# A change to a kernel

A Trainium2 kernel in raw Bass for eight cores. Each change is traced through the code before it is run; then its result is given, and at the end why.

## The inputs

From the reference program:

~~~python
D_MODEL = 1024
BATCH = 1
SEQ = 1024
DEPTH = 1
HEAD_DIM = 64
N_Q_HEADS = 8
N_KV_HEADS = 2
Q_PER_KV = N_Q_HEADS // N_KV_HEADS
ATTN_WIDTH = N_Q_HEADS * HEAD_DIM
KV_WIDTH = N_KV_HEADS * HEAD_DIM
WINDOW = 128
BLOCK = 128
N_BUCKETS = 32
MAX_DISTANCE = 128
CONV_WIDTH = D_MODEL - ATTN_WIDTH
CONV_GROUPS = 8
CONV_K = 3
IN_PROJ_WIDTH = ATTN_WIDTH + 2 * KV_WIDTH + 3 * CONV_WIDTH
D_FF = -(-8 * D_MODEL // (3 * 256)) * 256
N_MOD = 6
EPS = 1e-6
NEG_INF = -1e30
kernel_name = "hymba_swa_sink_shortconv_adaln_block"
_drawn_inputs = setup_inputs
def setup_inputs(seed: int = 0) -> dict:
    key = jax.random.key(seed)
    ks = jax.random.split(key, 20)
    f32 = jnp.float32
    n = lambda k, shape, scale: (jax.random.normal(k, shape, f32) * scale)
    return {
        "x": n(ks[0], (BATCH, SEQ, D_MODEL), 1.0),
        "c": n(ks[1], (BATCH, D_MODEL), 1.0),
        "rel_bias": n(ks[2], (N_BUCKETS, N_Q_HEADS), 0.5),
        "w_ada": n(ks[3], (DEPTH, D_MODEL, N_MOD * D_MODEL), D_MODEL ** -0.5),
        "b_ada": n(ks[4], (DEPTH, N_MOD * D_MODEL), 0.01),
        "g_norm1": 1.0 + n(ks[5], (DEPTH, D_MODEL), 0.02),
        "w_in": n(ks[6], (DEPTH, D_MODEL, IN_PROJ_WIDTH), D_MODEL ** -0.5),
        "sinks": n(ks[7], (DEPTH, N_Q_HEADS), 1.0),
        "conv_w": n(ks[8], (DEPTH, CONV_K, CONV_WIDTH), CONV_K ** -0.5),
        "g_attn_out": 1.0 + n(ks[9], (DEPTH, ATTN_WIDTH), 0.02),
        "g_conv_out": 1.0 + n(ks[10], (DEPTH, CONV_WIDTH), 0.02),
        "w_out": n(ks[11], (DEPTH, D_MODEL, D_MODEL), D_MODEL ** -0.5),
        "g_norm2": 1.0 + n(ks[12], (DEPTH, D_MODEL), 0.02),
        "w_gu": n(ks[13], (DEPTH, D_MODEL, 2 * D_FF), D_MODEL ** -0.5),
        "w_down": n(ks[14], (DEPTH, D_FF, D_MODEL), D_FF ** -0.5),
        "g_final": 1.0 + n(ks[15], (D_MODEL,), 0.02),
    }
def setup_inputs(seed=0):
    import zlib
    import numpy as np
    out = dict(_drawn_inputs(seed))
    spreads = {}
    factors = {'b_ada': 3.245,
     'g_norm1': 3.761,
     'sinks': 29.827,
     'g_attn_out': 69.672,
     'g_conv_out': 68.246,
     'g_norm2': 14.32,
     'g_final': 21.585}
    for name, (base, spread) in spreads.items():
        noise = np.random.default_rng([zlib.crc32(name.encode()), seed]).standard_normal(out[name].shape)
        drawn = base * np.exp(spread * noise) if base else spread * noise
        out[name] = __import__('jax').numpy.asarray(drawn.astype(out[name].dtype))
    for name, factor in factors.items():
        out[name] = (out[name] * factor).astype(out[name].dtype)
    return out
~~~

## The kernel

This version passes the check below. Parts that the changes do not touch are left out, as marked.

~~~python
from contextlib import ExitStack
import concourse.bass as bass
from concourse import mybir
CORES = 8
P = 128
SEQ = 1024
D = 1024
HEAD = 64
HQ = 8
HKV = 2
G = HQ // HKV
ATTN = HQ * HEAD
KVW = HKV * HEAD
CONV = D - ATTN
TAPS = 3
HALO = TAPS - 1
FF = 2816
# ... lines 18 to 21 left out
MASKED = -1e30
KC = D // P
HALF = 512
CC = CONV // P
AC = ATTN // P
FC = FF // P
FG = FF // (2 * P)
# ... lines 29 to 31 left out
V_COND, V_GN1, V_GN2 = 0, KC, 2 * KC
V_GATTN = 3 * KC
V_GCONV = V_GATTN + AC
V_TAPS = V_GCONV + CC
V_BIAS = V_TAPS + TAPS * CC
V_SINK = V_BIAS + 4 * KC
V_THERE = V_SINK + HQ
# ... lines 39 to 53 stand in the diff
C_WO = [AT["wo", half] for half in range(2)]
# ... lines 55 to 62 stand in the diff
PT = 2
PG = KC // PT
PLAIN = 2
PIECES = [(AT["gu", n], q * PARTS[AT["gu", n]] // PG, PT * q, PT) for n in range(FG) for q in range(PG)]
DOWN_FIRST = len(PIECES)
# ... lines 68 to 74 left out
        _at += _w
DOWN_HALF = sum(piece[0] == 0 for piece in DOWN_PIECES)
# ... lines 77 to 90 stand in the diff
        def sb(name, shape, dt=F32, stack=ctx):
            return stack.enter_context(nc.sbuf_tensor(name, shape, dt))
        def sem(name):
# ... lines 94 to 106 stand in the diff
        inv = sb("inv", [P, 6])
        root = sb("root", [P, 6])
# ... lines 109 to 120 left out
        with ExitStack() as fa:
# ... lines 122 to 134 left out
            conv = sb("conv", [P, CC, P], F32, fa)
            sq = sb("sq", [P, KC, P], F32, fa)
# ... lines 137 to 145 left out
        def flat(ap):
            return ap.rearrange("p a b -> p (a b)")
# ... lines 148 to 151 left out
        diag = flat(mT[0:HQ])[:, 0:DIAGS]
        diag_dram = nc.dram_tensor("diag_dram", (HQ, DIAGS), F32, kind="Internal").ap()
# ... lines 154 to 166 stand in the diff
            out_done out_attn_done group_copied x1_made x1_inv x1_squared x1_scaled x1_turned x1T_copied h2_hi h2_lo
            w_hi w_lo piece_done silu_done hid_made hid_turned act_hi act_lo act_copied
            down_done x2_scaled x2_begun x2_made x2_squared x2_gained y_inv y_made y_made_v stored""".split()
        S = {n: sem(n) for n in names}
# ... lines 171 to 176 stand in the diff
        block = ctx.enter_context(nc.Block())
        @block.sync
        def _(sp):
# ... lines 180 to 185 stand in the diff
            def wait_slot(n):
                m = n - SLOTS
                if m == -1:
                    sp.wait_ge(S["diag_made"], 1)
                elif m >= 0 and ORDER[m][0] in ("gu", "wd"):
                    sp.wait_ge(S["w_lo"], sum(piece[0] <= m for piece in PIECES))
                elif m >= 0:
                    kind, *which = ORDER[m]
                    if kind == "kv":
                        sp.wait_ge(S["kv_done"], 1)
                    elif kind == "q":
                        sp.wait_ge(S["q_done"], 1)
                    elif kind == "conv":
# ... lines 199 to 213 stand in the diff
                    sp.dma_start(diag_dram, diag).then_inc(S["diag_stored"], 16)
                elif n == C_Q:
                    sp.wait_ge(S["diag_stored"], 16)
# ... lines 217 to 227 stand in the diff
                    for part, w in enumerate(tiles):
                        load(n, w_down[half][:, (first + at) * HALF:(first + at + w) * HALF], w * HALF, part, at * HALF)
                        at += w
                    continue
                elif kind in ("kv", "q"):
                    src = {"kv": w_kv, "q": w_q}[kind]
                else:
                    src = {"conv": w_conv, "wo": w_out, "gu": w_gu}[kind][which[0]]
# ... lines 236 to 238 left out
            for half in range(2):
                sp.wait_ge(S[("y_made", "y_made_v")[half]], 1)
                sp.dma_start(out[:, half * HALF:(half + 1) * HALF], x2g[:, half * HALF:(half + 1) * HALF]).then_inc(S["stored"], 16)
            sp.wait_ge(S["stored"], 32)
        @block.gpsimd
        def _(pool):
# ... lines 245 to 247 left out
            pool.drain()
# ... lines 249 to 267 stand in the diff
                                   pattern=[[0, HQ], [-1, P]], channel_multiplier=-1)
# ... lines 269 to 291 stand in the diff
            pool.wait_ge(S["x2_squared"], 1)
# ... lines 293 to 311 stand in the diff
                             accum_out=sumsq[:, t:t + 1]).then_inc(S["x_summed"], 1)
            a.drain()
# ... lines 314 to 327 stand in the diff
                             bias=mod[:, 0, 0, k:k + 1]).then_inc(S["h_made"], 1)
            a.wait_ge(S["mod_made"], 1)
            for k in range(4):
                make_h(k)
# ... lines 332 to 339 stand in the diff
                r = slice(kv * HEAD, (kv + 1) * HEAD)
                a.activation(kz[r, kv, :], ps[r, B_KV, 0:TOK], ACT.Copy)
            a.activation(vtok[:].rearrange("p t n -> p (t n)"), ps[:, B_KV, TOK:2 * TOK], ACT.Copy).then_inc(S["kv_copied"], 1)
            a.wait_ge(S["q_done"], 1)
            a.activation(qT[:].rearrange("p j n -> p (j n)"), ps[:, B_Q, :], ACT.Copy).then_inc(S["q_copied"], 1)
            def exps(kv):
                a.wait_ge(S["max_ready"], kv + 1)
# ... lines 347 to 355 left out
            def copy_c(i):
# ... lines 357 to 359 left out
                a.activation(gate_c[:, i % 2, :], ps[:, B_CONV[i % 2], 0:TC], ACT.Copy).then_inc(S["c_copied"], 1)
            def copy_pT(kv):
                a.wait_ge(S["probs_turned"], kv + 1)
                b = B_PROBS[kv]
                a.activation(pT[:, kv].rearrange("p c g q -> p (c g q)"), ps[:, b:b + 2, :].rearrange("p c n -> p (c n)"),
                             ACT.Copy).then_inc(S["pT_copied"], 1)
            def square_conv(i):
# ... lines 367 to 373 stand in the diff
            normalise(0)
# ... lines 375 to 383 left out
            a.activation(sq[:, 0:AC, :].rearrange("p j n -> p (j n)"), ps[:, B_ATTN, :], ACT.Square).then_inc(S["attn_squared"], 1)
            for j in range(AC):
# ... lines 386 to 392 stand in the diff
                a.wait_ge(S[summed], 1)
                a.activation(sumsq[:, 4 + n:5 + n], ps[:, B_RMS[n], 0:1], ACT.Copy).then_inc(S["group_copied"], 1)
# ... lines 395 to 401 stand in the diff
                a.activation(x1T[:, 4 * half:4 * half + 4, :].rearrange("p k n -> p (k n)"), x1[:, half * HALF:(half + 1) * HALF], ACT.Square,
                             accum_out=sumsq[:, 2 + half:3 + half]).then_inc(S["x1_squared"], 1)
            a.drain()
# ... lines 405 to 419 left out
            def high(p):
                chunk, part, first, tiles = PIECES[p]
# ... lines 422 to 440 left out
            for n in range(FG):
                for q in range(2 if n == 0 else 0, PG):
                    high(PG * n + q)
                if n >= 1:
# ... lines 445 to 450 stand in the diff
            act_high(FG - 2)
            high(DOWN_FIRST + 2)
            high(DOWN_FIRST + 3)
            a.wait_ge(S["hid_turned"], FG)
            a.activation(act_last[:].rearrange("p k n -> p (k n)"), ps[:, B_HID[(FG - 1) % 2], 0:2 * P], ACT.Copy).then_inc(S["act_copied"], 1)
            act_high(FG - 1)
            def square_x2(n):
# ... lines 458 to 462 left out
                a.activation(flat(ps[:, B_GU[0]:B_GU[1] + 1, :])[:, c_], x2g[:, c_], ACT.Square,
# ... lines 464 to 472 stand in the diff
            square_x2(2)
            a.drain()
# ... lines 475 to 478 left out
            a.activation(x2g[:, 0:HALF], x2g[:, 0:HALF], ACT.Copy, scale=inv[:, 3:4]).then_inc(S["y_made"], 1)
        @block.vector
        def _(v):
            def inv_sqrt(n, dst, src, width, part, done=None):
# ... lines 483 to 486 left out
                v.drain()
                v.scalar_tensor_tensor(w, g, m4, g, ALU.mult, ALU.mult)
                v.drain()
                ins = v.scalar_tensor_tensor(dst, w, 3.0, g, ALU.add, ALU.mult)
# ... lines 491 to 496 stand in the diff
            for t in range(2):
# ... lines 498 to 542 stand in the diff
            for k in range(KC - 2, KC):
                v.tensor_scalar(hT[:, k, :], xT[:, k, :], mod[:, 0, 1, k:k + 1], mod[:, 0, 0, k:k + 1], ALU.mult, ALU.add).then_inc(S["h_made_v"], 1)
            v.wait_ge(S["bias_masked"], 1)
            v.tensor_scalar(bias[:, :, P:TOK], bias[:, :, P:TOK], col[:, V_THERE + 1:V_THERE + 2], None, ALU.add)
            v.drain()
# ... lines 548 to 565 left out
            def gated_conv(i):
                bank, uu, yy = ps[:, B_CONV[i % 2], :], u[:, i % 2, :], y[:, i % 2, :]
# ... lines 568 to 574 left out
                for j in range(1, TAPS):
                    v.drain()
                    v.scalar_tensor_tensor(yy, uu[:, j:j + P], col[:, tap + j * CC:tap + j * CC + 1], yy, ALU.mult, ALU.add)
                v.drain()
                v.tensor_tensor(conv[:, i, :], bank[:, 2 * TC:2 * TC + P], yy, ALU.mult).then_inc(S["conv_made"], 1)
            softmax(0)
            softmax(1)
            denominators(0)
# ... lines 583 to 595 stand in the diff
                v.scalar_tensor_tensor(x1[:, c_], ps[:, B_WO_ATTN[half], :], inv[:, 4:5], row[:, 0, c_], ALU.mult, ALU.mult)
                v.drain()
# ... lines 598 to 600 left out
                v.drain()
                v.tensor_tensor(x1[:, c_], x1[:, c_], row[:, 0, c_], ALU.add).then_inc(S["x1_made"], 1)
            v.wait_ge(S["x1_squared"], 1)
            v.tensor_scalar(mean4[:, 1:2], sumsq[:, 2:3], 4.0 / D, 4 * EPS, ALU.mult, ALU.add).then_inc(S["mean_made"], 1)
# ... lines 605 to 610 stand in the diff
                for k in range(4 * half, 4 * half + 4):
                    v.tensor_scalar(h2_full[:, k, :], x1T[:, k, :], mod[:, 1, 1, k:k + 1], mod[:, 1, 0, k:k + 1], ALU.mult, ALU.add)
                v.drain()
# ... lines 614 to 617 left out
            def low(p):
                chunk, part, first, tiles = PIECES[p]
                v.wait_ge(S["w_hi"], p + 1)
                if p >= LOWS:
                    v.wait_ge(S["piece_done"], p - LOWS + 1)
# ... lines 623 to 635 stand in the diff
            def hidden(n):
                v.wait_ge(S["silu_done"], n + 1)
                v.tensor_tensor(hid[:, n % 2, :], ps[:, B_GU[n % 2], 2 * P:4 * P], hid[:, n % 2, :], ALU.mult).then_inc(S["hid_made"], 1)
# ... lines 639 to 642 left out
            for n in range(FG):
                for q in range(1 if n == 0 else 0, PG):
                    low(PG * n + q)
                if n >= 1:
# ... lines 647 to 652 stand in the diff
            act_low(FG - 2)
            low(DOWN_FIRST + 2)
            act_low(FG - 1)
            def scale_x2(n):
                c_ = X2_PARTS[n]
                if n == 0:
                    v.wait_ge(S["piece_done"], DOWN_FIRST + DOWN_HALF)
# ... lines 660 to 678 left out
            v.scalar_tensor_tensor(mean4[:, 2:3], sumsq[:, X2_SUMS + 1:X2_SUMS + 2], 4.0 / D, mean4[:, 2:3], ALU.mult, ALU.add).then_inc(S["mean_made"], 1)
            v.drain()
            v.wait_ge(S["x2_squared"], 3)
            inv_sqrt(5, inv[:, 3:4], sumsq[:, X2_SUMS + 2:X2_SUMS + 3], D, mean4[:, 2:3], S["y_inv"])
            v.scalar_tensor_tensor(x2g[:, HALF:D], x2g[:, HALF:D], inv[:, 3:4], row[:, 2, HALF:D], ALU.mult, ALU.mult).then_inc(S["y_made_v"], 1)
        @block.tensor
        def _(pe):
# ... lines 686 to 719 stand in the diff
                    pe.wait_ge(S["h_made_v"], k - (KC - 2) + 1)
                pe.matmul(ps[:, B_KV, 0:TOK], kv[:, 0, k, :], hT[:, k, :], start=k == 0, stop=k == KC - 1)
# ... lines 722 to 732 left out
            def conv_tile(i):
                if i >= 2:
                    pe.wait_ge(S["conv_made"], i - 1)
                for m in range(3):
                    tile = 3 * i + m
                    chunk = C_CONV[tile // 4]
# ... lines 739 to 751 left out
            def pv(kv_):
                pe.wait_ge(S["pT_copied"], kv_ + 1)
                for c_ in range(2):
# ... lines 755 to 761 stand in the diff
                for g in range(G):
# ... lines 763 to 770 left out
            pv(0)
# ... lines 772 to 778 stand in the diff
                wait_loaded(pe, C_WO[half])
                w = slot(C_WO[half]).rearrange("p (k n) -> p k n", k=KC)
                for m in range(first, last):
# ... lines 782 to 814 stand in the diff
                    for m in range(2):
# ... lines 816 to 828 left out
            for n in range(FG):
                if n >= 2:
                    pe.wait_ge(S["hid_made"], n - 1)
                for q in range(PG + 1):
# ... lines 833 to 836 left out
                    if q >= 1:
# ... lines 838 to 853 stand in the diff
                if n >= 1:
# ... lines 855 to 857 left out
            for q in range(PLAIN):
                wait_loaded(pe, N_CHUNKS - 1, PARTS[N_CHUNKS - 1] - PLAIN + q)
                at = (FC - PLAIN - WD_CHUNKS[-1][1] + q) * HALF
# ... lines 861 to 873 left out
def kernel(x, c, rel_bias, w_ada, b_ada, g_norm1, w_in, sinks, conv_w, g_attn_out, g_conv_out, w_out,
# ... lines 875 to 878 left out
    def tiles(w):
        return w.reshape(-1, P, w.shape[1]).transpose(1, 0, 2)
    def vec(a):
        return a.reshape(-1, P).T
# ... lines 883 to 894 stand in the diff
    gate_b, gate_c, xc = (w_in[:, ATTN + 2 * KVW + i * CONV:ATTN + 2 * KVW + (i + 1) * CONV] for i in range(3))
    conv_cols = np.concatenate([m[:, i * P:(i + 1) * P] for i in range(CC) for m in (gate_c, xc, gate_b)], axis=1)
    w_conv = np.stack([column_tiles(conv_cols[:, n * HALF:(n + 1) * HALF]) for n in range(3)])
    out_rows = np.concatenate([w_out[0][:ATTN][paired], w_out[0][ATTN:]])
    gu = np.stack([tiles(np.concatenate([w_gu[0][:, n * 2 * P:(n + 1) * 2 * P], w_gu[0][:, FF + n * 2 * P:FF + (n + 1) * 2 * P]], axis=1)).reshape(P, -1)
                   for n in range(FG)])
    cols = np.concatenate(
# ... lines 902 to 904 left out
        + [np.repeat(sinks[0:1], P, axis=0)], axis=1)
# ... lines 906 to 913 stand in the diff
        "w_out": np.stack([tiles(out_rows[:, h * HALF:(h + 1) * HALF]).reshape(P, -1) for h in range(2)]),
# ... lines 915 to 919 left out
    for core in range(CORES):
        there = core > 0
        own = {
            "xs": np.ascontiguousarray(blocks[core:core + 2].transpose(1, 0, 2)),
            "cols": np.concatenate([cols, np.tile(np.array([[float(there), 0.0 if there else MASKED]], np.float32), (P, 1))], axis=1),
# ... lines 925 to 931 stand in the diff
    hymba_block(nc, *args, out)
    r = run_bass_kernel_spmd(nc, maps, core_ids=list(range(CORES)))
    return np.concatenate([res["out"] for res in r.results]).reshape(1, SEQ, D)
~~~

## The check

Each version is built for the chip and then run in the instruction-level simulator with its race detector on. The run must end, and the outputs must be finite and agree with the reference within bounds. A version can fail by a data race, a semaphore race, a deadlock, NaN or inf, wrong values, a read of memory that it has not written, or a refusal by the build. The simulator fills memory that was never written with NaN and refuses most reads of bytes that still belong to an earlier tile.

## Change 1, to the kernel above

~~~diff
--- before.py
+++ after.py
@@ -39,15 +39,15 @@
 V_COLS = V_THERE + 2
 SLOTS = 6
 SLOT = KC * HALF
-ORDER = [("mod", 0, 1, 0), ("mod", 0, 0, 0), ("mod", 0, 0, 1), ("mod", 0, 1, 1), ("kv",), ("q",),
-         ("conv", 0), ("mod", 1, 1, 0), ("conv", 1), ("gate", 0, 0), ("conv", 2), ("gate", 0, 1), ("wo", 0), ("wo", 1),
-         ("mod", 1, 0, 0), ("mod", 1, 0, 1), ("mod", 1, 1, 1)]
-ORDER += [("gu", g) for g in range(5)] + [("gate", 1, 0)] + [("gu", g) for g in range(5, FG - 2)]
-ORDER += [("gate", 1, 1), ("gu", FG - 2), ("gu", FG - 1)]
+ADA = [(1, 0), (0, 0), (1, 1), (0, 1), (2, 0), (2, 1), (4, 0), (3, 0), (4, 1), (3, 1), (5, 0), (5, 1)]
+ORDER = [("ada", i) for i in range(4)]
+ORDER += [("kv",), ("q",), ("conv", 0), ("conv", 1), ("conv", 2), ("wo", 0), ("ada", 4), ("ada", 5), ("wo", 1)]
+ORDER += [("ada", i) for i in range(6, 10)]
+ORDER += [("gu", 0), ("gu", 1), ("ada", 10), ("gu", 2), ("gu", 3), ("ada", 11)] + [("gu", g) for g in range(4, FG)]
 ORDER += [("wd", n) for n in range(6)]
 N_CHUNKS = len(ORDER)
-SUMMED = [("mod", 0, 1, 0), ("mod", 1, 1, 0), ("gate", 0, 0), ("gate", 0, 1), ("mod", 1, 0, 0), ("gate", 1, 0), ("gate", 1, 1)]
-SCALED = [("mod", 0, 1, 0), ("mod", 1, 1, 0), ("gate", 0, 1), ("mod", 1, 0, 0)]
+ON_DVE = (4, 5, 6, 7)
+ON_PE = tuple(i for i in range(len(ADA)) if i not in ON_DVE)
 AT = {chunk: n for n, chunk in enumerate(ORDER)}
 C_KV, C_Q = AT["kv",], AT["q",]
 C_CONV = [AT["conv", n] for n in range(3)]
@@ -55,8 +55,8 @@
 WD_CHUNKS = [(half, first, (2,) * ((min(KC, FC - first)) // 2)) for half in range(2) for first in range(0, FC, KC)]
 WD_CHUNKS[-1] = (*WD_CHUNKS[-1][:2], (2, 2, 1, 1))
 PARTS = [1] * N_CHUNKS
-for _chunk, _parts in ((("mod", 0, 0, 0), 2), (("mod", 0, 0, 1), 2), (("mod", 0, 1, 1), 4), (("mod", 1, 0, 0), 2), (("mod", 1, 1, 1), 4),
-                       (("gu", FG - 2), 2), (("gu", FG - 1), 2)):
+for _chunk, _parts in ((("ada", 0), 2), (("ada", 1), 2), (("ada", 2), 2), (("ada", 3), 2), (("ada", 7), 4), (("ada", 8), 2), (("ada", 9), 2),
+                       (("gu", 0), 4), (("gu", 1), 2), (("gu", FG - 2), 2), (("gu", FG - 1), 2)):
     PARTS[AT[_chunk]] = _parts
 for _n, (_, _, _tiles) in enumerate(WD_CHUNKS):
     PARTS[AT["wd", _n]] = len(_tiles)
@@ -77,14 +77,15 @@
 DOWN_EARLY = DOWN_HALF + 2
 X2_PARTS = [slice(0, HALF), slice(HALF, HALF + HALF // 2), slice(HALF + HALF // 2, D)]
 X2_SUMS = 6
-GATE_STEP = 9
+ROWS = 4
+GATE_STEPS = (2, 4)
 HIGHS, LOWS = 6, 4
 F32 = mybir.dt.float32
 F32R = mybir.dt.float32r
 ALU = mybir.AluOpType
 ACT = mybir.ActivationFunctionType
 AX = mybir.AxisListType
-def hymba_block(nc, xs, cols, rowvecs, bias_tables, ada_mod, ada_gate, w_kv, w_q,
+def hymba_block(nc, xs, cols, rowvecs, bias_tables, w_ada, w_kv, w_q,
                 w_conv, w_out, w_gu, w_down, out):
     ctx = ExitStack()
     with ctx:
@@ -94,13 +95,12 @@
             return ctx.enter_context(nc.semaphore(name))
         ring = sb("ring", [P, SLOTS, SLOT])
         x2 = sb("x2", [P, 2, D])
-        acc = sb("acc", [P, 2, D])
-        accg = sb("accg", [P, 2, HALF])
+        arow = sb("arow", [P, ROWS, HALF])
         row = sb("row", [P, 3, D])
         col = sb("col", [P, V_COLS])
         ident = sb("ident", [P, P])
         ones = sb("ones", [P, P])
-        cond = sb("cond", [P, KC])
+        condz = sb("condz", [P, KC, 32])
         mod = sb("mod", [P, 2, 2, KC])
         sumsq = sb("sumsq", [P, 9])
         mean4 = sb("mean4", [P, 3])
@@ -154,13 +154,13 @@
         ps = ctx.enter_context(nc.psum_tensor("ps", [P, 8, HALF], F32))
         B_KV, B_Q, B_SCORES, B_CONV = 0, 1, (2, 4), (6, 7)
         B_PROBS, B_ATTN, B_RMS, B_G1, B_WO_ATTN, B_WO_CONV, B_X1T = (0, 2), 4, (5, 4), (0, 1), (2, 3), (6, 7), 2
-        B_GAIN, B_DIAG, B_GU, B_HID, B_DOWN, B_G2 = 2, 6, (0, 1), (2, 3), (4, 5), (6, 7)
-        B_MOD = ((6, 4), (0, 6))
-        B_REST = 4
+        B_GAIN, B_DIAG, B_GU, B_HID, B_DOWN, B_G2 = 2, 7, (0, 1), (2, 3), (4, 5), (6, 7)
+        B_MULT = {0: 4, 1: 5, 2: 4, 3: 5, 8: 4, 9: 0, 10: 6, 11: 7}
+        B_MOD = (6, 1)
         names = """cols_loaded rows_loaded table_loaded x_loaded
-            const_made kz_cleared cond_made gain_spread gain_copied diag_summed diag_made diag_stored bias_loaded bias_masked
+            const_made kz_cleared row_cleared condz_cleared cond_made gain_spread gain_copied diag_summed diag_made diag_stored bias_loaded bias_masked
             x_summed rooted mean_made x_scaled x_turned xT_copied
-            mod_begun mod_multiplied mod_added mod_summed mod_made ada_scaled gate_added gate_summed gate_made h_made h_made_v
+            ada_multiplied ada_row ada_summed mod_made gate_made h_made h_made_v
             kv_done kv_copied q_done q_copied scores_done scores_read max_ready probs_ready den_ready probs_normed
             probs_turned pT_copied pv_done attn_squared attn_summed conv_done
             c_copied conv_made conv_squared conv_summed m_attn_made m_conv_made
@@ -171,6 +171,10 @@
         loaded = [[sem(f"loaded{b}_{part}") for part in range(4)] for b in range(SLOTS)]
         def slot(n):
             return ring[:, n % SLOTS, :]
+        def ada(i):
+            return slot(AT["ada", i]).rearrange("p (k n) -> p k n", k=KC)
+        def cond(k):
+            return condz[:, k, 0:1]
         def wait_loaded(engine, n, part=0):
             uses = sum(PARTS[m] > part for m in range(n % SLOTS, n + 1, SLOTS))
             engine.wait_ge(loaded[n % SLOTS][part], 16 * uses)
@@ -180,6 +184,7 @@
             sp.dma_start(col[:], cols).then_inc(S["cols_loaded"], 16)
             sp.dma_start(tables, bias_tables).then_inc(S["table_loaded"], 16)
             sp.dma_start(x2[:], xs).then_inc(S["x_loaded"], 16)
+            sp.wait_ge(S["row_cleared"], 1)
             sp.dma_start(flat(row[0:1]), rowvecs).then_inc(S["rows_loaded"], 16)
             def load(n, src, width, part=0, at=0):
                 sp.dma_start(slot(n)[:, at:at + width], src).then_inc(loaded[n % SLOTS][part], 16)
@@ -199,15 +204,10 @@
                         sp.wait_ge(S["conv_done"], (4 * which[0] + 3) // 3 + 1)
                     elif kind == "wo":
                         sp.wait_ge(S["out_done"], which[0] + 1)
-                    elif kind == "gate":
-                        sp.wait_ge(S["gate_added"], 2 * which[0] + which[1] + 1)
-                    elif ORDER[m] in SUMMED:
-                        sp.wait_ge(S["mod_begun"], 1 + [c for c in SUMMED if c[0] == "mod"].index(ORDER[m]))
-                    elif ORDER[m] == ("mod", 1, 0, 1):
-                        sp.wait_ge(S["mod_multiplied"], 1)
+                    elif which[0] in ON_PE:
+                        sp.wait_ge(S["ada_multiplied"], ON_PE.index(which[0]) + 1)
                     else:
-                        sub, group, half = which
-                        sp.wait_ge(S["mod_added"], (group + half + 1, 4)[sub])
+                        sp.wait_ge(S["ada_row"], which[0] + 1)
             for n, (kind, *which) in enumerate(ORDER):
                 if n == 1:
                     sp.wait_ge(S["diag_made"], 1)
@@ -217,11 +217,8 @@
                     sp.dma_start(bias[:, :, 0:P], bass.AP(tensor=diag_dram.tensor, offset=0,
                                                           ap=[[1, P], [DIAGS, HQ], [1, P]])).then_inc(S["bias_loaded"], 16)
                 wait_slot(n)
-                if kind == "mod":
-                    sub, group, half = which
-                    src = ada_mod[sub, 2 * group + half]
-                elif kind == "gate":
-                    src = ada_gate[which[0], which[1]]
+                if kind == "ada":
+                    src = w_ada[which[0]]
                 elif kind == "wd":
                     half, first, tiles = WD_CHUNKS[which[0]]
                     at = 0
@@ -249,19 +246,6 @@
             pool.affine_select(out=ident[:], in_=ident[:], compare_op=ALU.not_equal, fill=1.0, base=0,
                                pattern=[[-1, P]], channel_multiplier=1).then_inc(S["const_made"], 1)
             pool.memset(kz[:], 0.0).then_inc(S["kz_cleared"], 1)
-            def sum_tiles(dst, chunk, tiles, n):
-                w = slot(AT[chunk])[:, 0:tiles * n].rearrange("p (k n) -> p k n", n=n)
-                if chunk in SCALED:
-                    pool.wait_ge(S["ada_scaled"], SCALED.index(chunk) + 1)
-                else:
-                    wait_loaded(pool, AT[chunk])
-                    pool.tensor_tensor(w, w, cond[:, 0:tiles].unsqueeze(2).to_broadcast([P, tiles, n]), ALU.mult)
-                    pool.drain()
-                while tiles > 2:
-                    tiles //= 2
-                    pool.tensor_tensor(flat(w[:, 0:tiles, :]), flat(w[:, 0:tiles, :]), flat(w[:, tiles:2 * tiles, :]), ALU.add)
-                    pool.drain()
-                return pool.tensor_tensor(dst, w[:, 0, :], w[:, 1, :], ALU.add)
             def mask_bias():
                 pool.wait_ge(S["bias_loaded"], 16)
                 pool.affine_select(out=bias[:, :, P:TOK], in_=bias[:, :, 0:P], compare_op=ALU.is_gt, fill=MASKED, base=P - 1,
@@ -269,23 +253,7 @@
                 pool.drain()
                 pool.affine_select(out=bias[:, :, 0:P], in_=bias[:, :, 0:P], compare_op=ALU.is_ge, fill=MASKED, base=1 - P,
                                    pattern=[[0, HQ], [1, P]], channel_multiplier=1).then_inc(S["bias_masked"], 1)
-            for chunk in SUMMED:
-                kind, sub, *which = chunk
-                if chunk == SUMMED[1]:
-                    mask_bias()
-                if kind == "mod":
-                    if sub == 1:
-                        pool.wait_ge(S["mod_summed"], which[0] + 1)
-                    sum_tiles(acc[:, which[0], :], chunk, KC // 2, D).then_inc(S["mod_begun"], 1)
-                else:
-                    half = which[0]
-                    if sub == 1:
-                        pool.wait_ge(S["gate_summed"], half + 1)
-                    sum_tiles(accg[:, half, :], chunk, KC, HALF)
-                    pool.wait_ge(S["rows_loaded"], 16)
-                    pool.drain()
-                    one = accg[0:1, half, :]
-                    pool.tensor_tensor(one, one, row[0:1, sub, half * HALF:(half + 1) * HALF], ALU.add).then_inc(S["gate_added"], 1)
+            mask_bias()
             c_ = X2_PARTS[0]
             pool.wait_ge(S["x2_scaled"], 1)
             pool.tensor_tensor(x2g[:, c_], x2g[:, c_], x1[:, c_], ALU.add).then_inc(S["x2_begun"], 1)
@@ -293,19 +261,11 @@
             pool.tensor_tensor(x2g[:, c_], x2g[:, c_], row[:, 2, c_], ALU.mult).then_inc(S["x2_gained"], 1)
         @block.scalar
         def _(a):
-            def scale_ada(chunk):
-                tiles = KC // 2 if chunk[0] == "mod" else KC
-                w = slot(AT[chunk]).rearrange("p (k n) -> p k n", k=tiles)
-                parts = PARTS[AT[chunk]]
-                for k in range(tiles):
-                    if k * parts % tiles == 0:
-                        wait_loaded(a, AT[chunk], k * parts // tiles)
-                    ins = a.activation(w[:, k, :], w[:, k, :], ACT.Copy, scale=cond[:, k:k + 1])
-                ins.then_inc(S["ada_scaled"], 1)
             def take_root(n, src, width, part):
                 a.activation(root[:, n:n + 1], src, ACT.Sqrt, scale=4.0 / width, bias=part).then_inc(S["rooted"], 1)
             a.wait_ge(S["cols_loaded"], 16)
-            a.activation(cond[:], col[:, V_COND:V_COND + KC], ACT.Silu).then_inc(S["cond_made"], 1)
+            a.wait_ge(S["condz_cleared"], 1)
+            a.activation(condz[:, :, 0], col[:, V_COND:V_COND + KC], ACT.Silu).then_inc(S["cond_made"], 1)
             a.wait_ge(S["x_loaded"], 16)
             for t in range(2):
                 a.activation(xT[:, 4 * t:4 * t + 4, :].rearrange("p k n -> p (k n)"), x2[:, t, :], ACT.Square,
@@ -314,14 +274,15 @@
             a.wait_ge(S["const_made"], 1)
             for t in range(2):
                 take_root(t, sumsq[:, t:t + 1], D, mean4[:, 0:1])
+            a.wait_ge(S["gain_spread"], 1)
+            a.activation(row[:, 2, :], flat(ps[:, B_GAIN:B_GAIN + 2, :]), ACT.Copy).then_inc(S["gain_copied"], 1)
             for t in range(2):
                 a.wait_ge(S["x_turned"], t + 1)
                 a.activation(xT[:, :, t * P:(t + 1) * P], ps[:, 2 * t:2 * t + 2, :].rearrange("p b (k n) -> p (b k) n", n=P),
                              ACT.Copy).then_inc(S["xT_copied"], 1)
             def make_gate(sub, half, bank):
-                a.wait_ge(S["gate_summed"], 2 * sub + half + 1)
+                a.wait_ge(S["ada_summed"], ADA.index((2 + 3 * sub, half)) + 1)
                 a.activation(row[:, sub, half * HALF:(half + 1) * HALF], ps[:, bank, :], ACT.Copy).then_inc(S["gate_made"], 1)
-            scale_ada(SCALED[0])
             a.drain()
             def make_h(k):
                 a.activation(hT[:, k, :], xT[:, k, :], ACT.Identity, scale=mod[:, 0, 1, k:k + 1],
@@ -332,8 +293,6 @@
             a.wait_ge(S["mod_made"], 2)
             for k in range(4, KC - 2):
                 make_h(k)
-            a.wait_ge(S["gain_spread"], 1)
-            a.activation(row[:, 2, :], flat(ps[:, B_GAIN:B_GAIN + 2, :]), ACT.Copy).then_inc(S["gain_copied"], 1)
             a.wait_ge(S["kz_cleared"], 1)
             a.wait_ge(S["kv_done"], 1)
             for kv in range(HKV):
@@ -367,7 +326,6 @@
                 a.wait_ge(S["conv_made"], i + 1)
                 a.activation(sq[:, AC + i, :], conv[:, i, :], ACT.Square).then_inc(S["conv_squared"], 1)
                 a.activation(mT[:, AC + i, :], conv[:, i, :], ACT.Copy, scale=col[:, V_GCONV + i:V_GCONV + i + 1]).then_inc(S["m_conv_made"], 1)
-            scale_ada(SCALED[1])
             exps(0)
             exps(1)
             a.drain()
@@ -386,7 +344,6 @@
                 ins = a.activation(mT[:, j, :], ps[:, B_ATTN, j * P:(j + 1) * P], ACT.Copy, scale=col[:, V_GATTN + j:V_GATTN + j + 1])
             ins.then_inc(S["m_attn_made"], 1)
             square_conv(2)
-            scale_ada(SCALED[2])
             copy_c(3)
             square_conv(3)
             for n, summed in enumerate(("attn_summed", "conv_summed")):
@@ -395,7 +352,6 @@
                 a.drain()
                 take_root(2 + n, sumsq[:, 4 + n:5 + n], (ATTN, CONV)[n], mean4[:, 0:1])
             make_gate(0, 0, B_G1[0])
-            scale_ada(SCALED[3])
             make_gate(0, 1, B_G1[1])
             for half in range(2):
                 a.wait_ge(S["x1_made"], half + 1)
@@ -445,6 +401,9 @@
                     silu(n - 1)
                 if n >= 2:
                     act_high(n - 2)
+                if n - 1 in GATE_STEPS:
+                    half = GATE_STEPS.index(n - 1)
+                    make_gate(1, half, B_G2[half])
             high(DOWN_FIRST)
             high(DOWN_FIRST + 1)
             silu(FG - 1)
@@ -464,9 +423,6 @@
                              accum_out=sumsq[:, X2_SUMS + n:X2_SUMS + n + 1]).then_inc(S["x2_squared"], 1)
             for p in range(DOWN_FIRST + 4, len(PIECES)):
                 high(p)
-                if p - DOWN_FIRST in (DOWN_EARLY, DOWN_EARLY + 1):
-                    half = p - DOWN_FIRST - DOWN_EARLY
-                    make_gate(1, half, B_G2[half])
             a.activation(root[:, 5:6], mean4[:, 0:1], ACT.Sqrt)
             square_x2(0)
             square_x2(1)
@@ -491,6 +447,8 @@
                 if done is not None:
                     ins.then_inc(done, 1)
                 v.drain()
+            v.memset(condz[:], 0.0).then_inc(S["condz_cleared"], 1)
+            v.memset(row[:, 0:2, :], 0.0).then_inc(S["row_cleared"], 1)
             v.wait_ge(S["table_loaded"], 16)
             v.wait_ge(S["diag_summed"], 1)
             v.tensor_copy(diag, ps[0:HQ, B_DIAG, 0:DIAGS]).then_inc(S["diag_made"], 1)
@@ -498,45 +456,57 @@
                 v.wait_ge(S["x_summed"], t + 1)
                 inv_sqrt(t, inv[:, t:t + 1], sumsq[:, t:t + 1], D, mean4[:, 0:1])
                 v.tensor_scalar(xn[:, t, :], x2[:, t, :], inv[:, t:t + 1], None, ALU.mult).then_inc(S["x_scaled"], 1)
-            def add_mod(sub, g, half, steps=range(4)):
-                buf = acc[:, g, :]
-                chunk = AT["mod", sub, g, half]
-                for k in (4 * half + step for step in steps):
-                    if k % (4 // PARTS[chunk]) == 0:
-                        wait_loaded(v, chunk, k % 4 * PARTS[chunk] // 4)
-                    w = slot(chunk)[:, k % 4 * D:(k % 4 + 1) * D]
-                    if k == 0:
-                        ins = v.tensor_scalar(buf, w, cond[:, k:k + 1], None, ALU.mult)
+            def bias_row(i):
+                vec, half = ADA[i]
+                return row[:, vec // 3, half * HALF:(half + 1) * HALF] if vec in (2, 5) else None
+            def wait_row(i):
+                if i >= ROWS:
+                    v.wait_ge(S["ada_summed"], i - ROWS + 1)
+            def take_row(i):
+                wait_row(i)
+                v.wait_ge(S["ada_multiplied"], ON_PE.index(i) + 1)
+                products = ps[:, B_MULT[i], :]
+                if bias_row(i) is None:
+                    v.tensor_copy(arow[:, i % ROWS, :], products).then_inc(S["ada_row"], 1)
+                else:
+                    v.wait_ge(S["rows_loaded"], 16)
+                    v.tensor_tensor(arow[:, i % ROWS, :], products, bias_row(i), ALU.add).then_inc(S["ada_row"], 1)
+            def add_row(i):
+                wait_row(i)
+                buf, w, chunk = arow[:, i % ROWS, :], ada(i), AT["ada", i]
+                for k in range(KC):
+                    if k * PARTS[chunk] % KC == 0:
+                        wait_loaded(v, chunk, k * PARTS[chunk] // KC)
+                    if k > 0:
+                        v.drain()
+                        ins = v.scalar_tensor_tensor(buf, w[:, k, :], cond(k), buf, ALU.mult, ALU.add)
+                    elif bias_row(i) is not None:
+                        v.wait_ge(S["rows_loaded"], 16)
+                        v.scalar_tensor_tensor(buf, w[:, k, :], cond(k), bias_row(i), ALU.mult, ALU.add)
                     else:
-                        if k == 4 and g == 1:
-                            v.wait_ge(S["mod_begun"], (1, 2)[sub])
-                        v.drain()
-                        ins = v.scalar_tensor_tensor(buf, w, cond[:, k:k + 1], buf, ALU.mult, ALU.add)
-                    if k % 4 == 3:
-                        ins.then_inc(S["mod_added"], 1)
-            def make_mod(sub, g):
-                sums = ps[:, B_MOD[sub][g]:B_MOD[sub][g] + 2, :].rearrange("p b (k n) -> p b k n", n=P)
-                k = slice(4 * g, 4 * g + 4)
-                b_shift = V_BIAS + 2 * sub * KC + 4 * g
-                gain = (V_GN1, V_GN2)[sub] + 4 * g
-                v.wait_ge(S["mod_summed"], 2 * sub + g + 1)
-                v.tensor_tensor(mod[:, sub, 1, k], sums[:, 1, :, 0], col[:, b_shift + KC:b_shift + KC + 4], ALU.add)
-                v.tensor_tensor(mod[:, sub, 0, k], sums[:, 0, :, 0], col[:, b_shift:b_shift + 4], ALU.add)
-                v.drain()
-                if (sub, g) == (1, 0):
-                    rest = ps[:, B_REST:B_REST + 2, :].rearrange("p b (k n) -> p b k n", n=P)
-                    v.tensor_tensor(mod[:, sub, 1, k], mod[:, sub, 1, k], rest[:, 1, :, 0], ALU.add)
-                    v.tensor_tensor(mod[:, sub, 0, k], mod[:, sub, 0, k], rest[:, 0, :, 0], ALU.add)
-                    v.drain()
-                v.scalar_tensor_tensor(mod[:, sub, 1, k], mod[:, sub, 1, k], 1.0, col[:, gain:gain + 4],
-                                       ALU.add, ALU.mult).then_inc(S["mod_made"], 1)
+                        v.tensor_scalar(buf, w[:, k, :], cond(k), None, ALU.mult)
+                ins.then_inc(S["ada_row"], 1)
+            def mod_sums(i):
+                return ps[:, B_MOD[ADA[i][0] // 3], 16 * (i % 2) + 4 * ADA[i][1]:16 * (i % 2) + 4 * ADA[i][1] + 4]
+            def make_scale(sub, half):
+                i, k = ADA.index((1 + 3 * sub, half)), slice(4 * half, 4 * half + 4)
+                b = V_BIAS + (2 * sub + 1) * KC + 4 * half
+                gain = (V_GN1, V_GN2)[sub] + 4 * half
+                v.wait_ge(S["ada_summed"], i + 1)
+                v.tensor_tensor(mod[:, sub, 1, k], mod_sums(i), col[:, b:b + 4], ALU.add)
+                v.drain()
+                v.scalar_tensor_tensor(mod[:, sub, 1, k], mod[:, sub, 1, k], 1.0, col[:, gain:gain + 4], ALU.add, ALU.mult)
+            def make_shift(sub, half):
+                i, k = ADA.index((3 * sub, half)), slice(4 * half, 4 * half + 4)
+                b = V_BIAS + 2 * sub * KC + 4 * half
+                v.wait_ge(S["ada_summed"], i + 1)
+                v.tensor_tensor(mod[:, sub, 0, k], mod_sums(i), col[:, b:b + 4], ALU.add).then_inc(S["mod_made"], 1)
+            for half in range(2):
+                take_row(2 * half)
+                take_row(2 * half + 1)
+                make_scale(0, half)
+                make_shift(0, half)
             v.wait_ge(S["cond_made"], 1)
-            add_mod(0, 0, 0)
-            add_mod(0, 0, 1)
-            add_mod(0, 1, 1, range(0, 2))
-            make_mod(0, 0)
-            add_mod(0, 1, 1, range(2, 4))
-            make_mod(0, 1)
             v.tensor_scalar(nsink[:], col[:, V_SINK:V_SINK + HQ], -1.0, None, ALU.mult)
             v.wait_ge(S["xT_copied"], 2)
             v.drain()
@@ -583,13 +553,16 @@
             denominators(1)
             gated_conv(0)
             gated_conv(1)
+            add_row(4)
             gated_conv(2)
+            add_row(5)
             gated_conv(3)
             v.wait_ge(S["group_copied"], 1)
             inv_sqrt(2, inv[:, 4:5], sumsq[:, 4:5], ATTN, mean4[:, 0:1])
             v.wait_ge(S["group_copied"], 2)
             inv_sqrt(3, inv[:, 5:6], sumsq[:, 5:6], CONV, mean4[:, 0:1])
             for half in range(2):
+                add_row(6 + half)
                 c_ = slice(half * HALF, (half + 1) * HALF)
                 v.wait_ge(S["gate_made"], half + 1)
                 v.wait_ge(S["out_attn_done"], half + 1)
@@ -605,6 +578,8 @@
             v.drain()
             v.wait_ge(S["x1_squared"], 2)
             inv_sqrt(4, inv[:, 2:3], sumsq[:, 3:4], D, mean4[:, 1:2], S["x1_inv"])
+            make_scale(1, 0)
+            make_shift(1, 0)
             def full_h2(half):
                 v.drain()
                 v.wait_ge(S["x1T_copied"], half + 1)
@@ -623,13 +598,14 @@
                 v.tensor_tensor(wlo[:, p % LOWS, 0:tiles, :].rearrange("p k n -> p (k n)"),
                                 slot(chunk)[:, first * HALF:(first + tiles) * HALF],
                                 whi[:, p % HIGHS, 0:tiles, :].rearrange("p k n -> p (k n)"), ALU.subtract).then_inc(S["w_lo"], 1)
-            add_mod(1, 1, 1)
-            make_mod(1, 0)
             full_h2(0)
             low_h2(0)
             low(0)
             low_h2(1)
-            make_mod(1, 1)
+            take_row(8)
+            take_row(9)
+            make_scale(1, 1)
+            make_shift(1, 1)
             full_h2(1)
             low_h2(2)
             low_h2(3)
@@ -647,6 +623,8 @@
                     hidden(n - 1)
                 if n >= 2:
                     act_low(n - 2)
+                if n in GATE_STEPS:
+                    take_row(10 + GATE_STEPS.index(n))
             low(DOWN_FIRST)
             hidden(FG - 1)
             low(DOWN_FIRST + 1)
@@ -686,34 +664,48 @@
             pe.wait_ge(S["const_made"], 1)
             pe.wait_ge(S["table_loaded"], 16)
             pe.matmul(ps[0:HQ, B_DIAG, 0:DIAGS], rtab, onehot, start=True, stop=True).then_inc(S["diag_summed"], 1)
+            pe.wait_ge(S["rows_loaded"], 16)
+            for b in range(2):
+                ins = pe.matmul(ps[:, B_GAIN + b, :], ones[0:1, :], row[0:1, 2, b * HALF:(b + 1) * HALF], start=True, stop=True)
+            ins.then_inc(S["gain_spread"], 1)
+            def multiply_ada(i):
+                w, chunk = ada(i), AT["ada", i]
+                n = PARTS[chunk]
+                for k in range(KC):
+                    if k * n % KC == 0:
+                        wait_loaded(pe, chunk, k * n // KC)
+                    j = k % 4
+                    ins = pe.matmul(ps[32 * j:32 * j + 32, B_MULT[i], :], condz[:, k, :], w[:, k, :], start=k < 4, stop=k >= 4)
+                ins.then_inc(S["ada_multiplied"], 1)
+            def sum_mod(i):
+                pe.wait_ge(S["ada_row"], i + 1)
+                sub, at = ADA[i][0] // 3, 16 * (i % 2) + 4 * ADA[i][1]
+                for m in range(4):
+                    ins = pe.matmul(ps[:, B_MOD[sub], at + m:at + m + 1], arow[:, i % ROWS, m * P:(m + 1) * P], ones[:, 0:1], start=True, stop=True)
+                ins.then_inc(S["ada_summed"], 1)
+            def sum_gate(i, bank):
+                pe.wait_ge(S["ada_row"], i + 1)
+                pe.matmul(ps[:, bank, :], ones[:], arow[:, i % ROWS, :], start=True, stop=True).then_inc(S["ada_summed"], 1)
+            pe.wait_ge(S["cond_made"], 1)
+            multiply_ada(0)
             for t in range(2):
                 pe.wait_ge(S["x_scaled"], t + 1)
+                if t == 1:
+                    pe.wait_ge(S["gain_copied"], 1)
                 for k in range(KC):
                     ins = pe.transpose(ps[:, 2 * t + k // 4, (k % 4) * P:(k % 4 + 1) * P], xn[:, t, k * P:(k + 1) * P], ident[:])
                 ins.then_inc(S["x_turned"], 1)
-            def sum_mod(sub, g):
-                if (sub, g) == (1, 0):
-                    pe.wait_ge(S["mod_begun"], 3)
-                else:
-                    pe.wait_ge(S["mod_added"], 2 + g + sub)
-                for m in range(2 * 4):
-                    ins = pe.matmul(ps[:, B_MOD[sub][g] + m // 4, m % 4 * P:(m % 4 + 1) * P], acc[:, g, m * P:(m + 1) * P], ones[:], start=True, stop=True)
-                ins.then_inc(S["mod_summed"], 1)
-            def sum_gate(sub, half, bank):
-                pe.wait_ge(S["gate_added"], 2 * sub + half + 1)
-                pe.matmul(ps[:, bank, :], ones[:], accg[:, half, :], start=True, stop=True).then_inc(S["gate_summed"], 1)
-            pe.wait_ge(S["diag_made"], 1)
-            sum_mod(0, 0)
-            pe.wait_ge(S["rows_loaded"], 16)
+            multiply_ada(1)
+            sum_mod(0)
+            sum_mod(1)
+            multiply_ada(2)
+            sum_mod(2)
+            multiply_ada(3)
+            sum_mod(3)
             pe.wait_ge(S["xT_copied"], 2)
-            for b in range(2):
-                ins = pe.matmul(ps[:, B_GAIN + b, :], ones[0:1, :], row[0:1, 2, b * HALF:(b + 1) * HALF], start=True, stop=True)
-            ins.then_inc(S["gain_spread"], 1)
             wait_loaded(pe, C_KV)
             kv = slot(C_KV).rearrange("p (t k n) -> p t k n", t=4, k=KC)
             for k in range(KC):
-                if k == 4:
-                    sum_mod(0, 1)
                 if k < KC - 2:
                     pe.wait_ge(S["h_made"], k + 1)
                 else:
@@ -755,7 +747,6 @@
                     ins = pe.matmul(ps[kv_ * HEAD:(kv_ + 1) * HEAD, B_ATTN, :], vtok[:, c_, kv_ * HEAD:(kv_ + 1) * HEAD],
                                     pT[:, kv_, c_].rearrange("p g q -> p (g q)"), start=c_ == 0, stop=c_ == 1)
                 ins.then_inc(S["pv_done"], 1)
-            pe.wait_ge(S["gain_copied"], 1)
             pe.wait_ge(S["kv_copied"], 1)
             pe.wait_ge(S["q_copied"], 1)
             for kv_ in range(HKV):
@@ -772,7 +763,7 @@
             pv(1)
             pe.wait_ge(S["attn_squared"], 1)
             for j in range(AC):
-                ins = pe.matmul(ps[:, B_RMS[0], 0:P], sq[:, j, :], ones[:], start=j == 0, stop=j == AC - 1)
+                ins = pe.matmul(ps[:, B_RMS[0], 0:1], sq[:, j, :], ones[:, 0:1], start=j == 0, stop=j == AC - 1)
             ins.then_inc(S["attn_summed"], 1)
             conv_tile(3)
             def project(half, bank, first, last, done):
@@ -782,33 +773,30 @@
                     ins = pe.matmul(ps[:, bank[half], :], mT[:, m, :], w[:, m, :], start=m == first, stop=m == last - 1)
                 ins.then_inc(S[done], 1)
             pe.wait_ge(S["m_attn_made"], 1)
+            sum_gate(4, B_G1[0])
+            sum_gate(5, B_G1[1])
             project(0, B_WO_ATTN, 0, AC, "out_attn_done")
             pe.wait_ge(S["conv_squared"], CC)
             for i in range(CC):
-                ins = pe.matmul(ps[:, B_RMS[1], 0:P], sq[:, AC + i, :], ones[:], start=i == 0, stop=i == CC - 1)
+                ins = pe.matmul(ps[:, B_RMS[1], 0:1], sq[:, AC + i, :], ones[:, 0:1], start=i == 0, stop=i == CC - 1)
             ins.then_inc(S["conv_summed"], 1)
             pe.wait_ge(S["m_conv_made"], CC)
             project(0, B_WO_CONV, AC, KC, "out_done")
-            sum_gate(0, 0, B_G1[0])
             project(1, B_WO_ATTN, 0, AC, "out_attn_done")
-            sum_gate(0, 1, B_G1[1])
             project(1, B_WO_CONV, AC, KC, "out_done")
-            chunk = AT["mod", 1, 0, 1]
-            wait_loaded(pe, chunk)
-            pe.wait_ge(S["group_copied"], 2)
-            for m in range(2 * 4):
-                for k in range(KC // 2):
-                    ins = pe.matmul(ps[:, B_REST + m // 4, m % 4 * P:(m % 4 + 1) * P], slot(chunk)[:, k * D + m * P:k * D + (m + 1) * P],
-                                    cond[:, KC // 2 + k:KC // 2 + k + 1].to_broadcast([P, P]), start=k == 0, stop=k == KC // 2 - 1)
-            ins.then_inc(S["mod_multiplied"], 1)
+            pe.wait_ge(S["gate_made"], 2)
+            sum_mod(6)
+            sum_mod(7)
+            multiply_ada(8)
+            multiply_ada(9)
             for k in range(KC):
                 if k % 4 == 0:
                     pe.wait_ge(S["x1_scaled"], k // 4 + 1)
                 ins = pe.transpose(ps[:, B_X1T + k // 4, (k % 4) * P:(k % 4 + 1) * P], x1n[:, k * P:(k + 1) * P], ident[:])
                 if k % 4 == 3:
                     ins.then_inc(S["x1_turned"], 1)
-            sum_mod(1, 0)
-            sum_mod(1, 1)
+            sum_mod(8)
+            sum_mod(9)
             def high_products(p, bank, lhs, first_tile, tiles, start):
                 pe.wait_ge(S["w_hi"], p + 1)
                 for q in range(tiles):
@@ -838,16 +826,17 @@
                         low_products(PG * n + q - 1, B_GU[n % 2], h2, PT * (q - 1), PT, q == PG)
                 if n >= 1:
                     turn_hidden(n - 1)
-                if n == GATE_STEP:
-                    sum_gate(1, 0, B_G2[0])
+                if n in GATE_STEPS:
+                    multiply_ada(10 + GATE_STEPS.index(n))
+                if n - 1 in GATE_STEPS:
+                    half = GATE_STEPS.index(n - 1)
+                    sum_gate(10 + half, B_G2[half])
             def low_down(n):
                 half, first, tiles = DOWN_PIECES[n]
                 low_products(DOWN_FIRST + n, B_DOWN[half], act, first, tiles, half == 0 and first + tiles == FC)
             for n, (half, first, tiles) in enumerate(DOWN_PIECES):
                 if n == 1:
                     turn_hidden(FG - 1)
-                elif n == 3:
-                    sum_gate(1, 1, B_G2[1])
                 if half == 0:
                     pe.wait_ge(S["act_lo"], (first + tiles) // 2)
                 high_products(DOWN_FIRST + n, B_DOWN[half], act, first, tiles, first == 0)
@@ -883,12 +872,7 @@
     x, w_ada, b_ada, w_in = x[0], w_ada[0], b_ada[0], w_in[0]
     blocks = np.concatenate([np.zeros((P, D), x.dtype), x]).reshape(CORES + 1, P, D)
     paired = np.arange(ATTN).reshape(HKV, G, HEAD).transpose(1, 0, 2).reshape(-1)
-    mods = [w_ada[:, i * D:(i + 1) * D] for i in range(6)]
-    ada_mod = np.stack([np.stack([
-        tiles(np.concatenate([m[rows, cols] for m in pair], axis=1)).reshape(P, -1)
-        for cols in (slice(0, HALF), slice(HALF, D)) for rows in (slice(0, D // 2), slice(D // 2, D))])
-        for pair in (mods[0:2], mods[3:5])])
-    ada_gate = np.stack([np.stack([tiles(m[:, h * HALF:(h + 1) * HALF]).reshape(P, -1) for h in range(2)]) for m in (mods[2], mods[5])])
+    ada = np.stack([tiles(w_ada[:, v * D + h * HALF:v * D + (h + 1) * HALF]).reshape(P, -1) for v, h in ADA])
     def column_tiles(w):
         return w.reshape(KC, P, -1, P).transpose(1, 2, 0, 3).reshape(P, -1)
     kv_at = ATTN
@@ -906,8 +890,7 @@
     shared = {
         "rowvecs": np.concatenate([b_ada[2 * D:3 * D], b_ada[5 * D:6 * D], g_final]).reshape(1, -1),
         "bias_tables": np.concatenate([rel_bias, bucket_diagonals()], axis=1),
-        "ada_mod": ada_mod,
-        "ada_gate": ada_gate,
+        "w_ada": ada,
         "w_kv": column_tiles(w_in[:, kv_at:kv_at + 2 * KVW]),
         "w_q": column_tiles(w_in[:, :ATTN][:, paired]),
         "w_conv": w_conv,
@@ -925,7 +908,7 @@
         }
         maps.append({**shared, **own})
     nc = bacc.Bacc("TRN2", target_bir_lowering=False, num_devices=CORES)
-    order = ["xs", "cols", "rowvecs", "bias_tables", "ada_mod", "ada_gate", "w_kv", "w_q", "w_conv",
+    order = ["xs", "cols", "rowvecs", "bias_tables", "w_ada", "w_kv", "w_q", "w_conv",
              "w_out", "w_gu", "w_down"]
     args = [nc.dram_tensor(name, maps[0][name].shape, F32, kind="ExternalInput").ap() for name in order]
     out = nc.dram_tensor("out", (P, D), F32, kind="ExternalOutput").ap()
~~~

### Trace

1. The diff, hunk by hunk.
- ORDER, ADA, ON_DVE, ON_PE and PARTS: twelve `ada` chunks replace the mod/gate chunks in the 6-slot ring.
- Allocations: `acc` and `accg` go; `arow` [P,4,512] and `condz` [P,8,32] come.
- Banks: `B_MULT`, `B_MOD = (6, 1)`, `B_DIAG = 7`. Semaphores: `ada_multiplied`, `ada_row`, `ada_summed`, `row_cleared`, `condz_cleared`.
- SP: `wait_slot` and the rowvecs wait. Pool: only `mask_bias` and the x2 work remain.
- Scalar: Silu into `condz`; the gain copy moves earlier; `scale_ada` goes; the second gates move into the FG loop.
- Vector: memsets, `take_row`, `add_row`, `make_scale`, `make_shift`.
- Tensor: `multiply_ada`, `sum_mod`, `sum_gate`; one-column RMS sums; the gain spread moves earlier.
- Host: one `w_ada` stack.

2. Ring. Indices are ada0-3 at 0-3, kv 4, q 5, conv 6-8, wo0 9, ada4 10, ada5 11, wo1 12, ada6-9 13-16, gu0 17, gu1 18, ada10 19, gu2 20, gu3 21, ada11 22. Load 6 waits for `ada_multiplied` 1; load 16 (slot of ada4) for `ada_row` 5; load 21 (slot of ada8) for `ada_multiplied` 5, since ON_PE is 0,1,2,3,8,9,10,11; load 25 (slot of ada10) for 7. Each consumer runs before the chunk that replaces its bytes is needed. ada10 is used at the end of n=2 and gu6 only at n=6. No cycle appears here.

3. Startup: can the new waits lock? SP waits for `row_cleared`, posted by Vector's second memset, which has no wait before it. Scalar's Silu waits for `condz_cleared`, posted by the first memset. PE waits for `rows_loaded`, spreads the gain into banks 2 and 3, then multiplies ada0. Scalar copies the gain after the roots; the roots need neither transposes nor ada rows. The t=1 transposes, which overwrite banks 2 and 3, follow `pe.wait_ge(S["gain_copied"], 1)`. This drains forward.

4. `multiply_ada`. For k=0..3 the outputs are partitions 0, 32, 64, 96 with `start=k < 4`; k=4..7 accumulate in the same four quadrants. Does the second start destroy the first group? The Trainium skill's PSUM page says a first_mm clears one bank by the quadrants written, so four groups in four quadrants are independent. Each lhs is [128,32] with the condition in column 0 and zeros elsewhere, so all 128 partitions of the bank are written, 124 of them with zero. No unwritten byte reaches `take_row`.

5. Values. `sum_mod` contracts `arow` over partitions with `ones[:, 0:1]`; `sum_gate` broadcasts with `ones[:]`. The gate bias is in partition 0 of `row[:, 0:2]`, other partitions cleared by memset, so it is counted once. `add_row` leaves 128 partial sums, summed the same way. Row slot i % 4 is guarded by `ada_summed >= i - 3`: `add_row(4)` needs 1, `take_row(10)` needs 7. Columns at 16*(i%2)+4*half are 0, 16, 4, 20, matching `mod_sums`. The arithmetic agrees.

6. Bank reuse across phases. Banks 4 and 5 receive ada0-3 products; `take_row` reads them before `ada_row`, and PE's `sum_mod` waits on that before multiplying ada2 or ada3 into the same bank. Bank 4 for ada8 held the conv RMS sum; scalar copies it before the two gates, and PE waits for `gate_made` 2. Bank 0 for ada9 and bank 1 for sub-layer 1 are covered by that wait too. Bank 0 for gu0 follows `sum_mod(9)`, which waits for `ada_row` 10. These close.

7. Within bank 6, are Vector's reads ordered against PE's next write? Vector runs `take_row(0)`, `take_row(1)`, `make_scale(0, 0)`, `make_shift(0, 0)`. PE runs `multiply_ada(1)`, `sum_mod(0)`, `sum_mod(1)`. `sum_mod(1)` waits only for `ada_row >= 2`, posted by `take_row(1)`. `make_scale(0, 0)` waits for `ada_summed >= 1`, posted by `sum_mod(0)`. Nothing orders `make_scale`'s read of columns 0-3 of bank 6 against `sum_mod(1)`'s four writes to columns 16-19 of that bank, on all 128 partitions.

8. Would timing separate them anyway? `sum_mod(0)` can run while `take_row(1)` is still copying 512 columns, its `ada_row` 1 having been posted. When `take_row(1)` completes, Vector proceeds to a read whose semaphore probably already holds 1, and the same completion releases PE's write. Both are released by one event. The columns are disjoint, so this is no same-address race, but the PSUM page states that TensorE write against VectorE read on one bank × quadrant collides even at disjoint columns.

9. Other places with the same shape. `make_shift(0, 0)` waits for 2, and `sum_mod(2)` needs `ada_row` 3, posted after it on Vector's strict FIFO: ordered. `make_scale(0, 1)` waits for 3 while `sum_mod(3)` is released by `take_row(3)` directly before it: unordered in bank 6. `make_scale(1, 1)` waits for 9 while `sum_mod(9)` is released by `take_row(9)`: unordered in bank 1. The removed code gave each mod group its own bank pair, and `make_mod` waited for the whole group; that separation has gone.

10. Late gates. `multiply_ada(10)` writes bank 6 at n=2, `take_row(10)` reads it, and `sum_gate(10)` overwrites it at n=3 after `ada_row` 11; scalar copies after `ada_summed` 11. Bank 7 repeats this at n=4 and 5. Increments are posted in index order by one engine each, so no semaphore wait is ambiguous.

11. Weighing. Locks, values and unwritten reads close. The fault met first is Vector reading bank 6 in `make_scale(0, 0)` while `sum_mod(1)` writes it, recurring twice. Both sides are released by the same completion, so an overlap is likely. The remaining doubt is whether disjoint columns are reported on the simulated schedule. The expected failure is an unordered PSUM bank access.

Verdict before the run: it fails with a data race (chance of passing: 24 in 100).

### Result

The version failed with a data race.

~~~text
PsumBankConflict: PSUM bank conflict (core 0): DVE READ(ps) and the earlier PE WRITE(ps) both use PSUM bank 6, partitions 0-31, and nothing orders them: the earlier instruction is PE instruction #43 and engine DVE is only synchronized with PE instructions through #39.
Prior Instruction I-1193 :  PE Matmult out=[dt.float32@ps_set+3091:[[4096, 128], [1, 1]]] in=[dt.float32@ones_set:[[128, 128], [1, 1]], dt.float32@arow_set+896:[[2048, 128], [1, 128]]] start_tensor_calc=True stop_tensor_calc=True tile_size=(128, 128) tile_position=(0, 0)  update:S[ada_summed]++1
Current Instruction I-608 : DVE TensorTensor wait:S[ada_summed]>=1 out=[dt.float32@mod_set+8:[[32, 128], [1, 4]]] in=[dt.float32@ps_set+3072:[[4096, 128], [1, 4]], dt.float32@col_set+52:[[86, 128], [1, 4]]] op=AluOpType.add 
~~~

## Trying a fix

Step 7 found it: PE instruction #43 writes ps+3091, column 19 of bank 6, in `sum_mod(1)`; DVE's I-608, `make_scale(0, 0)`, reads from ps+3072 after `ada_summed` 1, so through #39 only. Waiting for `i + 2` also orders steps 9's places and the unlisted `make_scale(1, 0)` against `sum_mod(7)`.

~~~diff
--- before.py
+++ after.py
@@ -493,5 +493,5 @@
                 b = V_BIAS + (2 * sub + 1) * KC + 4 * half
                 gain = (V_GN1, V_GN2)[sub] + 4 * half
-                v.wait_ge(S["ada_summed"], i + 1)
+                v.wait_ge(S["ada_summed"], i + 2)
                 v.tensor_tensor(mod[:, sub, 1, k], mod_sums(i), col[:, b:b + 4], ALU.add)
                 v.drain()
~~~

Each scale row i has its shift row at i + 1, so the counts become 2, 4, 8 and 10. Both rows are posted before each wait, so no cycle arises. The next write to either bank follows a later `ada_row` or the shift's results. Memory is unchanged. The later bank handovers, ring waits and second gates were never reached by the stopped run; they appear ordered, but a hidden fault in left-out lines remains possible. Chance of passing: 83 in 100.

The patched version passed the check.

The run confirms that `i + 2` closes all four pairs and that no later fault follows; nothing was run on a chip. The patch cures the fault: each scale read now waits for PE's second sum. It gives up the overlap of `make_scale` with that sum and keeps the change's shared banks and one-column sums. No other printed place needs mending. The patched version here tests the four waits together.

## Why change 1 failed

The rule is the checker's and the Trainium skill's PSUM page: bank and quadrant count, not columns. Accesses by two different engines to one bank and quadrant must be ordered, reads included, either way round and directly or through other waits. Here the VectorE read had to wait for the TensorE write, or the write for the read.

In the kernel before change 1, `make_mod` waited for its whole group and the next group wrote another bank pair. A run on a chip can be harmed: the page measures TensorE write against VectorE read on one bank and quadrant as an error with wrong data. Whether the two overlap there was not run.

The trace in hindsight. Step 7 decided it, naming the pair and the bank that the message prints, and the columns that its addresses give. Step 11's "recurring twice" falls one short: beside the two pairs of step 9, `make_scale(1, 0)` waits for `ada_summed` 7 while `sum_mod(7)`, released by `ada_row` 8, writes the same bank 1. The printed lines show no order there, though lines nearby are left out; that pair was not run unpatched. Step 1's "only `mask_bias` and the x2 work remain" is too narrow: Pool still builds `ident` and clears `kz`, which does not touch the cause. Step 9's "its own bank pair" is also inexact: in `B_MOD = ((6, 4), (0, 6))` two groups share the pair at 6. The patched version orders all four pairs. The overlap remained "likely" in step 11; the result settles that the checker reports disjoint columns.

To carry over. When several small PE sums are packed into one PSUM bank, check that every access by another engine is ordered, directly or through other waits, against each PE write to the same bank and quadrant; separate columns do not help, while separate quadrants or banks do.
